# A change to a kernel

A Trainium2 kernel in Tile. Each change is traced through the code before it is run; then its result is given, and at the end why.

## The inputs

From the reference program:

~~~python
D_MODEL = 1024
BATCH = 1
SEQ = 2048
DEPTH = 1
GRID_W = 64
CTX_LEN = 256
HG_DIM = 128
HG_WIDTH = D_MODEL // 2
HG_HEADS = HG_WIDTH // HG_DIM
MLP_WIDTH = D_MODEL - HG_WIDTH
MLP_HEADS = 4
MLP_DIM = MLP_WIDTH // MLP_HEADS
MLP_CHUNK = 128
SCAN_CHUNK = 32
MIX_WIDTH = HG_WIDTH + MLP_WIDTH
PROJ_WIDTH = 5 * HG_WIDTH + 2 * MLP_WIDTH
D_FF = 2816
CONV_W = 3
EPS = 1e-6
kernel_name = "hybrid_hgrn2_gmlp_dit_prefix"
_drawn_inputs = setup_inputs
def setup_inputs(seed: int = 0) -> dict:
    key = jax.random.key(seed)
    ks = jax.random.split(key, 22)
    nrm = jax.random.normal
    L, D, F = DEPTH, D_MODEL, D_FF
    return {
        "x": nrm(ks[0], (BATCH, SEQ, D), jnp.float32),
        "c": nrm(ks[1], (BATCH, D), jnp.float32),
        "ctx": nrm(ks[2], (BATCH, CTX_LEN, D), jnp.float32),
        "c_ctx": nrm(ks[3], (D,), jnp.float32),
        "w_ada": nrm(ks[4], (L, D, 6 * D), jnp.float32) * (0.5 * D ** -0.5),
        "b_ada": nrm(ks[5], (L, 6 * D), jnp.float32) * 0.02,
        "norm_mix": 1.0 + 0.1 * nrm(ks[6], (L, D), jnp.float32),
        "norm_ffn": 1.0 + 0.1 * nrm(ks[7], (L, D), jnp.float32),
        "w_in": nrm(ks[8], (L, D, PROJ_WIDTH), jnp.float32) * D ** -0.5,
        "lb_logits_fwd": nrm(ks[9], (L, HG_WIDTH), jnp.float32),
        "lb_logits_bwd": nrm(ks[10], (L, HG_WIDTH), jnp.float32),
        "hg_norm": 1.0 + 0.1 * nrm(ks[11], (L, HG_WIDTH), jnp.float32),
        "sgu_norm_g": 1.0 + 0.1 * nrm(ks[12], (L, MLP_WIDTH), jnp.float32),
        "sgu_norm_b": 0.02 * nrm(ks[13], (L, MLP_WIDTH), jnp.float32),
        "w_spatial": nrm(ks[14], (L, MLP_HEADS, MLP_CHUNK, MLP_CHUNK), jnp.float32) * MLP_CHUNK ** -0.5,
        "b_spatial": 1.0 + 0.1 * nrm(ks[15], (L, MLP_HEADS, MLP_CHUNK), jnp.float32),
        "w_out": nrm(ks[16], (L, MIX_WIDTH, D), jnp.float32) * MIX_WIDTH ** -0.5,
        "w_up": nrm(ks[17], (L, D, 2 * F), jnp.float32) * D ** -0.5,
        "conv_w": nrm(ks[18], (L, CONV_W, CONV_W, F), jnp.float32) / CONV_W,
        "conv_b": 0.02 * nrm(ks[19], (L, F), jnp.float32),
        "w_down": nrm(ks[20], (L, F, D), jnp.float32) * F ** -0.5,
        "norm_final": 1.0 + 0.1 * nrm(ks[21], (D,), jnp.float32),
    }
def setup_inputs(seed=0):
    import zlib
    import numpy as np
    out = dict(_drawn_inputs(seed))
    spreads = {}
    factors = {'ctx': 200.0,
     'c_ctx': 123.725,
     'hg_norm': 3.737,
     'sgu_norm_g': 3.804,
     'sgu_norm_b': 25.181,
     'b_spatial': 3.641,
     'conv_b': 8.0}
    for name, (base, spread) in spreads.items():
        noise = np.random.default_rng([zlib.crc32(name.encode()), seed]).standard_normal(out[name].shape)
        drawn = base * np.exp(spread * noise) if base else spread * noise
        out[name] = __import__('jax').numpy.asarray(drawn.astype(out[name].dtype))
    for name, factor in factors.items():
        out[name] = (out[name] * factor).astype(out[name].dtype)
    return out
~~~

## The kernel

This version passes the check below. Parts that the changes do not touch are left out, as marked.

~~~python
from contextlib import ExitStack
import numpy as np
import concourse.bass as bass
from concourse import mybir
from concourse.masks import make_identity
from concourse._compat import with_exitstack
F32 = mybir.dt.float32
F32R = mybir.dt.float32r
BF16 = mybir.dt.bfloat16
U8 = mybir.dt.uint8
AF = mybir.ActivationFunctionType
ALU = mybir.AluOpType
PSUM = bass.MemoryType.PSUM
DRAM = bass.MemoryType.DRAM
P = 128
D = 1024
NK = D // P
SEQ = 2048
TH = SEQ // 2
NCH = TH // P
CTX = 256
HW = 512
NH = 4
FF = 2816
NF = FF // P
GW = 64
RH = TH // GW
EPS = 1e-6
LV = [1, 2, 4, 8, 16, 32, 64]
AL = 512
def level_masks():
    i = np.arange(P)
    m = []
    for b in LV:
        same = (i[:, None] // (2 * b)) == (i[None, :] // (2 * b))
        opp = (i[:, None] // b) != (i[None, :] // b)
        m.append(same & opp)
    m.append(np.eye(P, dtype=bool))
    return np.ascontiguousarray(np.stack(m, 1).reshape(P, 8 * P).astype(np.float32))
def view(t, off, dims):
    return bass.AP(t.tensor, t.offset + off, [list(t.ap[0])] + [list(d) for d in dims])
class Tensor:
    def __init__(self, engine):
        self.engine, self.t = engine, 0.0
    def matmul(self, out, lhsT, rhs, **kw):
        n = 1
        for _, count in rhs.ap[1:]:
            n *= count
        self.t += n / 2400 + 0.0135 if rhs.dtype == F32R else 2 * max(0.112, n / 1200 + 0.005)
        return self.engine.matmul(out, lhsT, rhs, **kw)
    def transpose(self, out, in_, identity):
        self.t += 0.109
        return self.engine.transpose(out, in_, identity)
@with_exitstack
def tile_trunk(ctx, tc, x, c, cx, c_ctx, w_ada, b_ada, norm_mix, norm_ffn, w_in, hg_norm, sgu_g, sgu_b,
               w_sp, b_sp, w_out, w_up, conv_w, conv_b, w_down, norm_final, masks, out):
    nc = tc.nc
    V, S, G, T = nc.vector, nc.scalar, nc.gpsimd, Tensor(nc.tensor)
    ld = nc.sync.dma_start
    st = nc.sync.dma_start
    pin = tc.keep_in_program_order
    x = x[0]
    w_ada, w_in, w_out, w_up, w_down = w_ada[0], w_in[0], w_out[0], w_up[0], w_down[0]
    cst = ctx.enter_context(tc.tile_pool(name="cst", bufs=1))
    dr = ctx.enter_context(tc.tile_pool(name="dr", bufs=1, space=DRAM))
    ident = cst.tile([P, P], F32, name="ident")
    make_identity(nc, ident)
    ones = cst.tile([P, P], F32, name="ones")
    G.memset(ones, 1.0)
    vec = cst.tile([P, 50], F32, name="vec")
    taps = cst.tile([P, 9 * NF], F32, name="taps")
    mhalf = cst.tile([P, 8], F32, name="mhalf")
    G.memset(mhalf, -0.5)
    nmix, nffn, hgn, sgg, sgb, cvb = (vec[:, 0:8], vec[:, 8:16], vec[:, 16:20], vec[:, 20:24], vec[:, 24:28], vec[:, 28:50])
    a1 = cst.tile([P, 2, 8], F32, name="a1")
    s1 = cst.tile([P, 2, 8], F32, name="s1")
    a2 = cst.tile([P, 8], F32, name="a2")
    s2 = cst.tile([P, 8], F32, name="s2")
    cs2 = cst.tile([P, 8, 2], F32, name="cs2")
    g_d = dr.tile([2, D], F32, name="g_d")
    oT_d = [dr.tile([P, NK, TH], F32, name=f"oT{hh}") for hh in range(2)]
    xh_d = dr.tile([P, NK, TH], F32, name="xh_d")
    xl_d = dr.tile([P, NK, TH], F32, name="xl_d")
    wo_d = dr.tile([P, NK, 2, D], F32, name="wo_d")
    xn_d = [dr.tile([P, D], F32, name=f"xn{i}") for i in range(2 * NCH)]
    def rstd(pool, ss, n, scale, bias=EPS):
        r = pool.tile([P, 8], F32, tag="rs", name="rs")
        G.tensor_scalar(out=r[:, :n], in0=ss, scalar1=scale, scalar2=bias, op0=ALU.mult, op1=ALU.add)
        r2 = pool.tile([P, 8], F32, tag="rs2", name="rs2")
        G.tensor_tensor(out=r2[:, :n], in0=r[:, :n], in1=mhalf[:, :n], op=ALU.pow)
        return r2
    def split(hi, lo, raw, eng=None, keep=lambda i: i):
        keep(S.copy(hi, raw))
        (eng or G).tensor_sub(lo, raw, hi.bitcast(F32))
    def mm3(ps, lhi, llo, rhi, rlo, first, last):
        T.matmul(ps, lhi, rhi, start=first, stop=False)
        T.matmul(ps, lhi, rlo, start=False, stop=False)
        T.matmul(ps, llo, rhi, start=False, stop=last)
    class Pump:
        def __init__(self):
            self.tasks, self.soon, self.at = [], [], 0.0
        def add(self, g):
            self.tasks.append(g)
        def later(self, fn, wait):
            self.soon.append((T.t + wait, fn))
        def step(self):
            while self.tasks:
                try:
                    wait = next(self.tasks[0])
                except StopIteration:
                    self.tasks.pop(0)
                    continue
                self.at = T.t + wait
                return
        def slot(self):
            due = [fn for at, fn in self.soon if at <= T.t]
            self.soon = [e for e in self.soon if e[0] > T.t]
            for fn in due:
                fn()
            if self.tasks and T.t >= self.at:
                self.step()
        def drain(self):
            while self.tasks:
                self.step()
        def flush(self):
            while self.soon:
                todo, self.soon = self.soon, []
                for _, fn in todo:
                    fn()
    hg_q, bg_q = Pump(), Pump()
    def slot():
        hg_q.slot()
        bg_q.slot()
    es1, esh, esk, esw = ExitStack(), ExitStack(), ExitStack(), ExitStack()
    with es1:
        ps = es1.enter_context(tc.tile_pool(name="ps1", bufs=1, space=PSUM, reuse_waits="tile"))
        p1 = es1.enter_context(tc.tile_pool(name="p1", bufs=1, reuse_waits="tile"))
        pm = es1.enter_context(tc.tile_pool(name="pm", bufs=1, reuse_waits="tile"))
        pk = esk.enter_context(tc.tile_pool(name="pk", bufs=1, side="right", reuse_waits="tile"))
        ph = esh.enter_context(tc.tile_pool(name="ph", bufs=1, side="right", reuse_waits="tile"))
        wa = [p1.tile([P, NK, TH], F32, tag=t, name="wa", align_bytes=AL) for t in ("xl", "xh")]
        wsT = pm.tile([P, NH, P], F32, name="wsT")
        rh = pm.tile([P, NH, P], F32, name="rh")
        msk = pm.tile([P, 8, P], U8, name="msk")
        hf = [pm.tile([P, P], F32, name=f"hf{h}") for h in range(NH)]
        hb = [pm.tile([P, P], F32, name=f"hb{h}") for h in range(NH)]
        tb0 = [pm.tile([P, NCH], F32, name=f"tb0_{h}") for h in range(NH)]
        def bank(tag):
            return ps.tile([P, 512], F32, tag=tag, name=tag, bufs={"pj": 3, "sc": 2, "mi": 3}[tag])
        def raw_tile():
            return p1.tile([P, D], F32, tag="raw", name="raw", bufs=3)
        w_n, w_raw, w_free = [0], {}, [0, 1]
        def load_raw(key):
            raw = raw_tile().rearrange("p (k c) -> p k c", c=P)
            ld(raw, w_in[:, key[0]:key[0] + P].rearrange("(k p) c -> p k c", p=P))
            w_raw[key] = raw
        def split_w(key):
            if key not in w_raw:
                load_raw(key)
            raw, at = w_raw.pop(key), w_free.pop(0)
            hi = p1.tile([P, NK, P], F32R, tag=f"whi{at}", name="whi", align_bytes=AL)
            lo = p1.tile([P, NK, P], F32R, tag=f"wlo{at}", name="wlo", align_bytes=AL)
            w_n[0] += 1
            split(hi, lo, raw, V if w_n[0] < 8 or w_n[0] < 20 and w_n[0] % 2 else G)
            return hi, lo, at
        def x_sums():
            return pm.tile([P, 8], F32, tag="xss", name="xss", bufs=2)
        def x_square(xs, ss, i0=0):
            for i, xt in enumerate(xs):
                jk = pm.tile([P, D], BF16, tag="acc", name="xjk")
                S.activation(jk, xt, AF.Square, accum_out=ss[:, i0 + i:i0 + i + 1])
        def x_scale(xs, ss):
            r = rstd(pm, ss[:, :len(xs)], len(xs), 1.0 / D)
            for i, xt in enumerate(xs):
                V.tensor_scalar(out=xt, in0=xt, scalar1=r[:, i:i + 1], scalar2=None, op0=ALU.mult)
        def x_mod(pt, which, k, hi, lo, n, eng):
            fl = pm.tile([P, 512], F32, tag="sig", name="xfl", bufs=2)
            V.tensor_scalar(out=fl[:, :n], in0=pt, scalar1=a1[:, which, k:k + 1], scalar2=s1[:, which, k:k + 1],
                            op0=ALU.mult, op1=ALU.add)
            split(hi, lo, fl[:, :n], eng)
        def rows_of(src, t0, n):
            return [src[(t0 + i) * P:(t0 + i + 1) * P, :] for i in range(n)]
        cc = pm.tile([P, 2, 8], F32, name="cc")
        ld(cc[:, 0, :], c[0].rearrange("(p k) -> p k", k=8))
        ld(cc[:, 1, :], c_ctx.rearrange("(p k) -> p k", k=8))
        sg = pm.tile([P, 2, 8], F32, name="sg")
        S.activation(sg, cc, AF.Sigmoid)
        V.tensor_mul(cs2.rearrange("p k w -> p w k"), cc, sg)
        wv = w_ada.rearrange("(p k) e -> p k e", k=8)
        wts, rows = {}, {}
        pct = [bank("mi"), bank("mi"), bank("mi"), bank("sc")]
        xc = [raw_tile() for i in range(2)]
        acc = ph.tile([P, 2, 512], F32, tag="S", name="acc")
        G.memset(acc, 0.0)
        def load_ada(g, n):
            for q in range(2):
                t = wa[n // 2][:, 4 * (n % 2) + 2 * q:4 * (n % 2) + 2 * q + 2, :]
                wts[g, q] = t.rearrange("p a (b e) -> p (a b) e", e=512)
                ld(wts[g, q], wv[:, 4 * q:4 * q + 4, g * 512:(g + 1) * 512])
        def load_bias(g, tag):
            rows[g] = pm.tile([2, 512], F32, tag=tag, name="rows", bufs=2 if tag == "ot" else 1)
            ld(rows[g], b_ada[0:1, g * 512:(g + 1) * 512].broadcast_to([2, 512]))
        def ada_rows(g):
            pa = bank("pj")
            for k in range(8):
                T.matmul(pa[:2, :], cs2[:, k, :], wts[g, k // 4][:, k % 4, :], start=(k == 0), stop=(k == 7))
            V.tensor_add(rows[g], rows[g], pa[:2, :])
            pv = bank("pj")
            for j in range(4):
                T.transpose(pv[:, 2 * j:2 * j + 2], rows[g][:, j * P:(j + 1) * P], ident[:2, :2])
            put_ada(g, [pv[:, w:8:2] for w in range(2)])
        def put_ada(g, cols):
            sl = slice(4 * (g % 2), 4 * (g % 2) + 4)
            for w in range(2):
                if g < 2:
                    V.tensor_copy(s1[:, w, sl], cols[w])
                else:
                    V.scalar_tensor_tensor(out=a1[:, w, sl], in0=cols[w], scalar=1.0, in1=nmix[:, sl],
                                           op0=ALU.add, op1=ALU.mult)
        chl = pk.tile([P, NK, CTX], F32R, tag="F", name="ch", align_bytes=AL)
        cll = ph.tile([P, NK, CTX], F32R, tag="Q", name="cl", align_bytes=AL)
        def ctx_mod(k):
            x_mod(pct[k // 2][:, (k % 2) * 256:(k % 2) * 256 + 256], 1, k, chl[:, k, :], cll[:, k, :], CTX,
                  V if k % 2 else G)
        load_ada(2, 0)
        for i in range(2):
            ld(xc[i], cx[0][i * P:(i + 1) * P, :])
        load_bias(2, "ot")
        for w in range(2):
            ld(acc[0:1, w, :], b_ada[0:1, 0:512])
        load_ada(0, 1)
        vr = pm.tile([50, P], F32, tag="gu", name="vr", bufs=2)
        for a, n, r0 in ((norm_mix[0], 8, 0), (norm_ffn[0], 8, 8), (hg_norm[0], 4, 16), (sgu_g[0], 4, 20),
                         (sgu_b[0], 4, 24), (conv_b[0], 22, 28)):
            ld(vr[r0:r0 + n, :], a.rearrange("(r p) -> r p", p=P))
        load_ada(1, 2)
        load_bias(1, "ot")
        load_raw((0, CTX))
        load_ada(3, 3)
        load_bias(3, "acc")
        nxt = {}
        pv = bank("sc")
        T.transpose(pv[:, :50], vr, ident[:50, :50])
        V.tensor_copy(vec, pv[:, :50])
        ada_rows(2)
        ss = x_sums()
        x_square(xc, ss)
        x_scale(xc, ss)
        for k in range(NK):
            for i in range(2):
                o = (k % 2) * 256 + i * P
                T.transpose(pct[k // 2][:, o:o + P], xc[i][:, k * P:(k + 1) * P], ident)
        for k in range(8):
            for w in range(2):
                V.scalar_tensor_tensor(out=acc[:, w, :], in0=wts[0, k // 4][:, k % 4, :], scalar=cs2[:, k, w:w + 1],
                                       in1=acc[:, w, :], op0=ALU.mult, op1=ALU.add)
        nxt[0, CTX] = split_w((0, CTX))
        load_raw((HW, CTX))
        load_raw((2 * HW, CTX))
        xg = [ph.tile([P, D], F32, tag=t, name="xg", bufs=2) for t in ("vt", "vt", "sgt", "sgt")]
        x_rows = [x[i * P:(i + 1) * P, :] for i in range(2 * NCH)]
        for i in range(4):
            ld(xg[i], x_rows[i])
        ada_rows(1)
        pz = bank("pj")
        for w in range(2):
            for j in range(4):
                o = 2 * (4 * w + j)
                T.matmul(pz[:, o:o + 2], acc[:, w, j * P:(j + 1) * P], ones[:, :2], start=True, stop=True)
        put_ada(0, [pz[:, 8 * w:8 * w + 8:2] for w in range(2)])
        for k in range(4):
            ctx_mod(k)
        nxt[HW, CTX] = split_w((HW, CTX))
        ada_rows(3)
        for k in range(4, NK):
            ctx_mod(k)
        xl = p1.tile([P, NK, TH], F32R, tag="xl", name="xl", align_bytes=AL)
        xh = p1.tile([P, NK, TH], F32R, tag="xh", name="xh", align_bytes=AL)
        def x_first(g0, xs):
            for k in range(NK):
                pt = bank("mi")
                for i in range(4):
                    T.transpose(pt[:, i * P:(i + 1) * P], xs[i][:, k * P:(k + 1) * P], ident)
                sl = slice(g0 * P, g0 * P + 512)
                x_mod(pt, 0, k, xh[:, k, sl], xl[:, k, sl], 512, V if k % 2 else G)
                if k % 2:
                    yield 1.6
        done = set()
        def x_start():
            xk = [pk.tile([P, 2, D], F32, tag="K", name="xk", bufs=2, align_bytes=AL) for i in range(2)]
            xs = [xk[i // 2][:, i % 2, :] for i in range(4)]
            ss, ss2 = x_sums(), x_sums()
            for q in range(2):
                x_square(xg[2 * q:2 * q + 2], ss, 2 * q)
                for i in range(2 * q, 2 * q + 2):
                    ld(xs[i], x_rows[4 + i])
                if q:
                    x_scale(xg, ss)
                yield 2.0
            for i, w in enumerate(x_first(0, xg)):
                if i in (1, 2):
                    x_square(xs[2 * i - 2:2 * i], ss2, 2 * i - 2)
                if i == 3:
                    x_scale(xs, ss2)
                yield w
            done.add("x0a")
            yield 3.0
            yield from x_first(4, xs)
        def x_second():
            xk = pk.tile([P, 2, D], F32, tag="K", name="xk2", bufs=2, align_bytes=AL)
            sp = pk.tile([P, 4, 512], F32R, tag="K", name="sp", bufs=2, align_bytes=AL)
            xs = [xk[:, 0, :], xk[:, 1, :]]
            n = 0
            for g in range(0, NCH, 2):
                for i in range(2):
                    ld(xs[i], x_rows[NCH + g + i])
                yield 6.0
                ss = x_sums()
                x_square(xs, ss)
                x_scale(xs, ss)
                yield 6.0
                for k in range(0, NK, 2):
                    pt = bank("mi")
                    for kk in range(2):
                        for i in range(2):
# ... lines 326 to 335 left out
        def misc():
            for l in range(0, 8, 4):
                mf = pm.tile([P, 4, P], F32, tag="gu", name="mf", bufs=2)
# ... lines 339 to 341 left out
            wsr = pm.tile([P, NH, P], F32, tag="nt", name="wsr", bufs=2)
            ld(wsr, w_sp[0].rearrange("h p q -> p h q"))
            bsb = pm.tile([P, NH, P], F32, tag="nt", name="bsb", bufs=2)
# ... lines 345 to 358 left out
        def conv_taps():
            cw = conv_w[0].rearrange("a b (f p) -> (a b f) p", p=P)
            for i in range(2):
                tr = pm.tile([99, P], F32, tag="nt", name="tr", bufs=2)
                ld(tr, cw[i * 99:(i + 1) * 99, :])
                yield 5.0
                pv = bank("mi")
                T.transpose(pv[:, :99], tr, ident[:99, :99])
                V.tensor_copy(taps[:, i * 99:(i + 1) * 99], pv[:, :99])
        def level_update(arr, W, B, tot, kk):
            n = W // (2 * B)
            nb = W // B
            o = view(arr, 0, [[2 * B, n], [W + B, 2], [1, B]])
            if kk:
                t = view(tot, nb + 1, [[2, n], [-(nb + 1), 2], [0, B]])
            else:
                t = view(tot, 1, [[2, n], [nb - 1, 2], [0, B]])
            V.tensor_mul(o, o, t)
        def next_tot(tot, W, B):
            nb = W // B
            od = B in (1, 4, 16, 64)
            t2 = ph.tile([P, 2 * (W // (2 if od else 4))], F32, tag=f"T{int(od)}", name="tot")
            t2 = t2[:, :nb].rearrange("p (d n) -> p d n", d=2)
            V.tensor_mul(t2, tot[:, :, 0::2], tot[:, :, 1::2])
            return t2
        def run_banks(banks, peek=None):
            keys = [(b[0], b[2]) for b in banks]
            tail = [(peek, 512)] if peek is not None else []
            for i, (col, n0, n, sink, pre) in enumerate(banks):
# ... lines 388 to 407 left out
                if keys[i] not in keys[i + 1:]:
                    w_free.append(nxt.pop(keys[i])[2])
        def tile_banks(col, sink, W=TH, pre=None):
            return [(col, n0, min(512, W), sink, pre if n0 == 0 else None) for n0 in range(0, W, 512)]
        def sink_gate(F, K, d_t, d_k):
            def f(n0, n, pj):
                S.activation(F[:, d_t, n0:n0 + n], pj, AF.Sigmoid)
                S.activation(K[:, d_k, n0:n0 + n], pj, AF.Sigmoid, scale=-1.0)
            return f
        def sink_gate_x(F, K, d_t, d_k):
            def f(n0, n, pj):
                S.activation(F[:, d_t, n0:n0 + n], pj, AF.Sigmoid)
                if d_k == 0:
                    o = view(K, n0, [[2, n // 2], [TH + 1, 2]])
                else:
                    o = view(K, n0 + TH, [[2, n // 2], [1 - TH, 2]])
                S.activation(o, pj.rearrange("p (m h) -> p m h", h=2), AF.Sigmoid, scale=-1.0)
            return f
        def level_keys(K, B, tot):
            W, nb = TH, TH // B
            K2 = pk.tile([P, 2, W], F32, tag="K", name="K2", bufs=2, align_bytes=AL)
# ... lines 429 to 445 left out
        def sink_v(vt):
            def f(n0, n, pj):
                vc = pm.tile([P, 512], F32, tag="vv", name="vv", bufs=2)
                S.copy(vc[:, :n], pj)
                def g():
                    pt = bank("mi")
                    for i in range(n // P):
                        T.transpose(pt[:, i * P:(i + 1) * P], vc[:, i * P:(i + 1) * P], ident)
                    S.copy(vt[:, n0:n0 + n], pt[:, :n])
                hg_q.later(g, 2.2)
            return f
        def ctx_state(h, F, K, vt):
# ... lines 458 to 467 left out
            kt = ph.tile([P, 512], F32, tag="on", name="ckt", bufs=2)
# ... lines 469 to 475 left out
            for d, dst in ((0, hf[h]), (1, hb[h])):
                a, b = (0, 1) if d == 0 else (1, 0)
                t = ph.tile([P, P], F32, tag="cdh", name="cdh", bufs=2)
# ... lines 479 to 482 left out
        def need(q, what):
            while what not in done:
                assert q.tasks
                q.step()
        def marked(g, what):
            yield from g
            done.add(what)
        cS = ph.tile([P, 4, CTX], F32, tag="S", name="cS")
        cf = ph.tile([P, NCH + 1, P], F32, tag="fs", name="cf")
        cb = ph.tile([P, NCH + 1, P], F32, tag="bst", name="cb")
# ... lines 493 to 500 left out
            def pre(h=h):
                if h >= 2:
                    need(hg_q, ("ctx", h - 2))
                if h:
                    F, K, vt = sets[(h - 1) % 2]
                    hg_q.add(marked(ctx_state(h - 1, F, K, vt), ("ctx", h - 1)))
# ... lines 507 to 510 left out
        def ctx_last():
            hg_q.add(marked(ctx_state(NH - 1, *sets[1]), ("ctx", NH - 1)))
        qb_d = [dr.tile([P, TH], F32, name=f"qb{h}") for h in range(NH)]
        op_d = [dr.tile([P, TH], F32, name=f"op{h}") for h in range(NH)]
        dh_d = [dr.tile([P, TH], F32, name=f"dh{h}") for h in range(NH)]
        sg_d = [dr.tile([P, TH], F32, name=f"sg{h}") for h in range(NH)]
        def sgu(hh, h):
            z, u = {}, {}
            def both(n0):
                if n0 in z and n0 in u:
                    zt = z.pop(n0)
                    G.tensor_mul(zt, zt, u.pop(n0))
                    st(oT_d[hh][:, 4 + h, n0:n0 + 512], zt)
            def su(n0, n, pj):
                u[n0] = pm.tile([P, 512], F32, tag="gu", name="gu", bufs=2)
                S.activation(u[n0], pj, AF.Gelu)
                both(n0)
            def sv(n0, n, pj):
                gv = pm.tile([P, 512], F32, tag="vv", name="gv", bufs=2)
                S.activation(gv, pj, AF.Gelu)
                def ln():
# ... lines 532 to 534 left out
                    bs = pm.tile([P, 4, 6], F32, tag="bs", name="bs", bufs=2)
                    mv = pm.tile([P, 4, 2], F32, tag="mv", name="mv", bufs=2)
# ... lines 537 to 540 left out
                    nt = pm.tile([P, 512], F32, tag="nt", name="nt", bufs=2)
# ... lines 542 to 544 left out
                    def mix():
                        pz = bank("mi")
                        for i in range(4):
                            T.matmul(pz[:, i * P:(i + 1) * P], nt[:, i * P:(i + 1) * P], wsT[:, h, :],
                                     start=True, stop=True)
                        V.scalar_tensor_tensor(out=nt.rearrange("p (c q) -> p c q", q=P),
                                               in0=pz.rearrange("p (c q) -> p c q", q=P), scalar=sgg[:, h:h + 1],
                                               in1=view(rh, h * P, [[0, 4], [1, P]]), op0=ALU.mult, op1=ALU.add)
                        z[n0] = nt
                        both(n0)
# ... lines 555 to 557 left out
        def o_norm(o):
            ss = ph.tile([P, 4], F32, tag="oss", name="oss", bufs=2)
            for i in range(4):
                jk = ph.tile([P, P], BF16, tag="ojk", name="ojk", bufs=2)
                S.activation(jk, o[:, i * P:(i + 1) * P], AF.Square, accum_out=ss[:, i:i + 1])
            r = rstd(ph, ss, 4, 1.0 / P)
            on = ph.tile([P, 512], F32, tag="on", name="on", bufs=2)
            V.tensor_mul(on.rearrange("p (c q) -> p c q", q=P), o.rearrange("p (c q) -> p c q", q=P),
                         view(r, 0, [[1, 4], [0, P]]))
            return on
        def o_gate(hh, h, g0, on, sg):
            pt = bank("mi")
            for i in range(4):
                T.transpose(pt[:, i * P:(i + 1) * P], on[:, i * P:(i + 1) * P], ident)
            ot = pm.tile([P, 512], F32, tag="ot", name="ot", bufs=2)
            V.scalar_tensor_tensor(out=ot, in0=pt, scalar=hgn[:, h:h + 1], in1=sg[:, g0:g0 + 512],
                                   op0=ALU.mult, op1=ALU.mult)
            st(oT_d[hh][:, h, g0:g0 + 512], ot)
# ... lines 576 to 588 left out
        def hg(hh, h, F, K, qs, vt, sgt):
            kd = ph.tile([P, TH], F32, tag="T1", name="kd")
            G.tensor_add(kd, K[:, 0, :], K[:, 1, :])
            Q = ph.tile([P, 2, TH], F32, tag="Q", name="Q", align_bytes=AL)
# ... lines 593 to 595 left out
            sc = ph.tile([P, NCH, P], F32, tag="S", name="sc")
# ... lines 597 to 605 left out
            for l, B in enumerate(LV):
# ... lines 607 to 619 left out
                K = level_keys(K, B, tot)
# ... lines 621 to 624 left out
            kt = pk.tile([P, 2, TH], F32, tag="K", name="kt", bufs=2, align_bytes=AL)
# ... lines 626 to 636 left out
            fs = ph.tile([P, NCH + 1, P], F32, tag="fs", name="fs")
            bs_ = ph.tile([P, NCH + 1, P], F32, tag="bst", name="bs_")
# ... lines 639 to 658 left out
            for g in range(0, NCH, 4):
# ... lines 660 to 670 left out
                else:
                    ot = pm.tile([P, 512], F32, tag="ot", name="op", bufs=2)
# ... lines 673 to 681 left out
        def wo_load(t):
            ld(t.bitcast(F32), wo_d[:, len(wo)])
            wo.append(t)
        def wo_early(tag):
            wo_load(pk.tile([P, 2, D], F32R, tag=tag, name="wo", bufs=2 if tag == "K" else 1, align_bytes=AL))
        def deferred(h):
            t = ph.tile([P, 2, TH], F32, tag="Q", name="Qb", align_bytes=AL)
            Qb, sgt = t[:, 0, :], t[:, 1, :]
            op = ph.tile([P, TH], F32, tag="S", name="op")
            bs_ = ph.tile([P, NCH + 1, P], F32, tag="bst", name="bs2")
# ... lines 692 to 712 left out
        def ada_block(e):
            col = 2 * D + e * 512
            acc = pm.tile([P, 512], F32, tag="acc", name="acc")
# ... lines 716 to 727 left out
            if e in (0, 1, 6, 7):
                T.matmul(pa[:1, :], ones[:, :1], acc, start=True, stop=True)
                gr = pm.tile([P, 512], F32, tag="ot", name="gr", bufs=2)
# ... lines 731 to 741 left out
        def w_out_ops():
            for k in range(NK):
                for n in range(2):
# ... lines 745 to 750 left out
                    hi = pm.tile([P, 512], F32, tag="acc", name="wo_hi")
# ... lines 752 to 756 left out
        def silu(dst, scale):
            def f(n0, n, pj):
                t = pm.tile([P, 512], F32, tag="sig", name="sig", bufs=2)
                S.activation(t, pj, AF.Sigmoid)
                V.scalar_tensor_tensor(out=dst[:, n0:n0 + n], in0=pj, scalar=scale, in1=t, op0=ALU.mult, op1=ALU.mult)
            return f
        def head(hh, h):
# ... lines 764 to 766 left out
            def pre_v():
                if before[0] >= 0:
                    need(hg_q, (before[0], before[1], "end"))
                t["sgt"] = ph.tile([P, TH], F32, tag="sgt", name="sgt", bufs=2)
                t["vt"] = ph.tile([P, TH], F32, tag="vt", name="vt", bufs=2)
            def pre_q():
                if prev[0] >= 0:
                    need(hg_q, (prev[0], prev[1], "diag"))
                t["qs"] = ph.tile([P, TH], F32, tag="qs", name="qs")
            def pre_g():
                if prev[0] >= 0:
                    need(hg_q, (prev[0], prev[1], "keys"))
                else:
                    need(bg_q, "x1")
                    for e in range(8):
                        bg_q.add(ada_block(e))
                    bg_q.add(w_out_ops())
                    bg_q.add(conv_taps())
                t["F"] = pk.tile([P, 2, TH], F32, tag="F", name="F", align_bytes=AL)
                t["K"] = pk.tile([P, 2, TH], F32, tag="K", name="K", bufs=2, align_bytes=AL)
            def post():
                hg_q.add(marked(hg(hh, h, t["F"], t["K"], t["qs"], t["vt"], t["sgt"]), (hh, h, "end")))
                if hh == 1:
                    hg_q.add(deferred(h))
            front = tile_banks(4 * HW + h * P, lambda: silu(t["sgt"], 1.0), TH, pre_v)
            front += tile_banks(2 * HW + h * P, lambda: sink_v(t["vt"]))
            front += tile_banks(3 * HW + h * P, lambda: silu(t["qs"], float(P) ** -0.5), TH, pre_q)
# ... lines 794 to 796 left out
        def sgu_banks(hh, h):
            t = {}
            def pre():
                need(bg_q, "misc")
                t["s"] = sgu(hh, h)
            cu, cv = 5 * HW + h * P, 6 * HW + h * P
            return tile_banks(cv, lambda: t["s"][1], TH, pre) + tile_banks(cu, lambda: t["s"][0])
        def with_post(banks, post):
            col, n0, n, sink, pre = banks[0]
            def both():
                post()
                if pre is not None:
                    pre()
            return [(col, n0, n, sink, both)] + banks[1:]
# ... lines 811 to 821 left out
        def sgu_part(hh, h, which):
            if (hh, h) not in half_s:
                half_s[hh, h] = sgu_banks(hh, h)
            return half_s[hh, h][:2] if which == "v" else half_s[hh, h][2:]
# ... lines 826 to 852 left out
        def open_wo():
# ... lines 854 to 856 left out
            pw = esw.enter_context(tc.tile_pool(name="pw", bufs=1, side="right", reuse_waits="tile"))
            first_o.append(lambda: pw.tile([P, 2, NK, P], F32R, tag="o", name="o", align_bytes=AL))
            early = len(wo)
            def load():
                raw = raw_tile().rearrange("p (k c) -> p k c", c=P)
                ld(raw, oT_d[0][:, :, 0:P])
                for k in range(early, NK):
                    wo_load(pw.tile([P, 2, D], F32R, name=f"wo{k}", align_bytes=AL))
                yield 17.0
                o = first_o[0]()
                split(o[:, 0], o[:, 1], raw, V, pin)
                first_o.append(o)
                yield 0.0
# ... lines 870 to 872 left out
        def wo_hook():
            if pre0 is not None:
                pre0()
            nxt[seq[-1][0], 512] = split_w((seq[-1][0], 512))
            open_wo()
# ... lines 878 to 882 left out
    pb = ctx.enter_context(tc.tile_pool(name="pb", bufs=1, reuse_waits="tile"))
    px = esx.enter_context(tc.tile_pool(name="px", bufs=1, reuse_waits="tile"))
    ps2 = esp.enter_context(tc.tile_pool(name="ps2", bufs=1, space=PSUM, reuse_waits="tile"))
    NR = 4
    xah = pb.tile([P, NR, 4, 512], F32R, tag="xah", name="xah", align_bytes=AL)
    xal = pb.tile([P, NR - 1, 4, 512], F32R, tag="xal", name="xal", align_bytes=AL)
    def ubank():
        return ps2.tile([P, 512], F32, tag="up", name="up", bufs=4)
    def dbank():
        return ps2.tile([P, 2, 512], F32, tag="dn", name="dn", bufs=2)
    def a_tiles():
        return tuple(px.tile([P, 4, P], F32R, tag=w, name=w, bufs=4, align_bytes=AL) for w in ("Ah", "Al"))
    def v_tile():
        return px.tile([P, TH + GW], F32, tag="cv", name="cv", bufs=3)
    def c_tile():
        return px.tile([P, NK, P], F32R, tag="fl", name="fl", bufs=2, align_bytes=AL)
    def raw_tile2(j):
        return px.tile([P, 4, 2 * P], F32, tag=f"raw{j}", name="raw")
    class Unit:
        def __init__(self, hh, kind, p, slots):
            self.slots = slots
            self.hh, self.kind, self.f = hh, kind, 2 * p
            self.raw, self.A, self.s2 = [], {}, None
        def load_half(self, k):
            col = self.f * P + (FF if self.kind == "g" else 0)
            raw = raw_tile2(self.slots[k])
            ld(raw, w_up[k * 512:(k + 1) * 512, col:col + 2 * P].rearrange("(k p) c -> p k c", p=P))
            self.raw.append(raw)
        def load(self):
            for k in range(2):
                self.load_half(k)
        def prep(self, i):
# ... lines 915 to 918 left out
            if i == 1:
                self.s2 = (c_tile()[:, :4, :].bitcast(F32) if self.slots[0] == 1 else
                           px.tile([P, 4, P], F32, tag="s1", name="s2"))
# ... lines 922 to 940 left out
        at = first[n] if n < 2 else [14 * (n // 2) + 2 * i + 3 * (n % 2) for i in range(7)]
        prods += [(at[i], u, i) for i in range(7)]
    prods = [(u, i) for _, u, i in sorted(prods, key=lambda t: t[0])]
    LOOK = 3
# ... lines 945 to 949 left out
    yd = [dr.tile([P, 2, 7, 4, 512], F32, name=f"yd{hh}") for hh in range(2)]
    def prep(n):
        if n < len(prods):
            prods[n][0].prep(prods[n][1])
            if n in raw_at:
                raw_at[n]()
    with tc.tile_pool(name="po", bufs=1, reuse_waits="tile") as po:
        def second_norm(hh, g0, xs, ss, bank_, first, step):
# ... lines 958 to 962 left out
            for k in range(4):
# ... lines 964 to 977 left out
                hi = px.tile([P, 7, P], F32R, tag="yst", name="yst", bufs=2, align_bytes=AL)
# ... lines 979 to 988 left out
        tiles = [(0, g) for g in range(NCH)] + [(1, g) for g in range(NCH)]
        nt_ = len(tiles)
        def fetch_o(t):
            hh, g = tiles[t]
            raw = raw_tile2(2 * (t % 2 == 0)).rearrange("p a b -> p (a b)").rearrange("p (k c) -> p k c", c=P)
            ld(raw, oT_d[hh][:, :, g * P:(g + 1) * P])
            return raw
        def split_o(t, raw):
            o = po.tile([P, 2, NK, P], F32R, tag="o", name="o", align_bytes=AL) if t % 2 else first_o[0]()
            split(o[:, 0], o[:, 1], raw, V, pin)
            return o
        def fetch_x(t):
            xt = raw_tile2(2 if t == nt_ - 1 else 1 + 2 * (t % 2))
            ld(xt.rearrange("p a b -> p (a b)"), x[t * P:(t + 1) * P, :])
            return xt.rearrange("p a b -> p (a b)")
# ... lines 1004 to 1006 left out
        xs = []
        for t, (hh, g) in enumerate(tiles):
            if g % 2 == 0:
                ss = px.tile([P, 2], F32, tag="ss", name="ss", bufs=2)
# ... lines 1011 to 1045 left out
    gs_d = [dr.tile([P, 2, GW], F32, name=f"gs{f}") for f in range(NF)]
    as_d = [dr.tile([P, GW], F32, name=f"as{f}") for f in range(NF)]
    m_d = [dr.tile([P, SEQ], F32, name=f"m{f}") for f in range(NF)]
    pf = esx.enter_context(tc.tile_pool(name="pf", bufs=1, reuse_waits="tile"))
    B = [[xah[:, i] if i < NR else None, xal[:, i] if i < NR - 1 else None] for i in range(7)]
    far = [(i, w) for i in range(7) for w in range(2) if B[i][w] is None]
    for i, w in far:
        B[i][w] = pf.tile([P, 4, 512], F32R, name=f"y{'hl'[w]}{i}", align_bytes=AL if (i, w) == far[0] else None)
    def load_b(hh, i, w):
        ld(B[i][w].bitcast(F32), yd[hh][:, w, i])
    for i, w in far:
        load_b(0, i, w)
    RW = GW + 2
    gp = [pf.tile([P, RH + 2, RW], F32, name=f"gp{i}") for i in range(4)]
# ... lines 1060 to 1062 left out
    def g_rows(hh, f, n2):
        return view(gp[f % 4], (1 + 2 * n2) * RW + 1, [[4 * RW, 4], [RW, 2], [1, GW]])
    def v_cols(hh, f, n2):
        return view(vals[hh, f], hh * GW + n2 * P, [[2 * P, 4], [1, P]])
    vals, work, tapped = {}, [], set()
    out_v, back = [0], []
    def edge(hh, f):
        e = edges[:, f % 4]
        if hh:
            ld(e[:, 0, :], gs_d[f][:, 1, :])
            ld(e[:, 1, :], as_d[f])
        return e
# ... lines 1075 to 1105 left out
    def conv_step():
        while work:
            for w in work[:2]:
                try:
                    if next(w) != "full":
                        return True
                except StopIteration:
                    work.remove(w)
                    break
            else:
                return False
        return False
    def need(which, key):
        while key not in which:
            if not conv_step():
                back.pop(0)
                out_v[0] -= 1
    def put_m(hh, f):
        vt = vals[hh, f]
        if hh == 0:
            st(m_d[f][:, :TH - GW], vt[:, :TH - GW])
            st(as_d[f], vt[:, TH - GW:TH])
        else:
            st(m_d[f][:, TH - GW:], vt)
        back.append(now[0] + 6)
    def quad(p, kind):
        return p.rearrange("p (j c) -> p j c", c=P) if kind == "a" else p.rearrange("p (j r c) -> p j r c", r=2, c=GW)
    def after(u, i, p):
        hh, f, kind = u.hh, u.f, u.kind
        if i == 0:
            t = pf.tile([P, 2 * 512], F32, tag="keep", name="keep", bufs=2)
# ... lines 1137 to 1145 left out
        c, n2, add = {1: (0, 0, u.u), 4: (1, 1, u.u3), 5: (0, 1, u.u3), 6: (1, 0, u.u)}[i]
# ... lines 1147 to 1172 left out
    NX = NR + NR - 1
    def wd_tile(f):
        if f in (0, NR):
            tag, n = ("xah", NR) if f == 0 else ("xal", NR - 1)
            t = pb.tile([P, n, 2, D], F32R, tag=tag, name="wd_" + tag, align_bytes=AL)
            for i in range(n):
                wd[f + i] = t[:, i, 0, :], t[:, i, 1, :]
        elif f >= NX:
            wd[f] = tuple(pd_.tile([P, D], F32R, name=f"w{w}{f}") for w in "hl")
        return wd[f]
    def load_w(f, raw):
        ld(raw, w_down[f * P:(f + 1) * P, :])
        raws["w", f] = raw
    def load_m(tg, f, raw):
        ld(raw, m_d[f][:, tg * 512:(tg + 1) * 512])
        raws[tg, f] = raw
    def cast_w(f):
        raw = raws.pop(("w", f))
        V.tensor_mul(raw, raw, g2[0])
        split(*wd_tile(f), raw, V)
    def cast_m(tg, f, hi, lo):
        split(hi, lo, raws.pop((tg, f)), V)
        ms[tg, f] = hi, lo
    def down(pds, i, tg, f, halves=(0, 1)):
        m, w = ms[tg, f], wd[f]
        for n in halves:
            mm3(pds[i][:, n, :], m[0][:, i * P:(i + 1) * P], m[1][:, i * P:(i + 1) * P],
                w[0][:, n * 512:(n + 1) * 512], w[1][:, n * 512:(n + 1) * 512], f == 0, f == NF - 1)
# ... lines 1201 to 1205 left out
    NP = len(prods)
# ... lines 1207 to 1211 left out
    for n, (u, i) in enumerate(prods):
# ... lines 1213 to 1217 left out
        hi, lo = u.A[i]
# ... lines 1219 to 1223 left out
        if n == 12:
            edges = px.tile([P, 7, P], F32R, tag="yst", name="edges", bufs=2, align_bytes=AL).bitcast(F32)
# ... lines 1226 to 1245 left out
    ps3 = ctx.enter_context(tc.tile_pool(name="ps3", bufs=1, space=PSUM, reuse_waits="tile"))
    def groups():
        return [ps3.tile([P, 2, 512], F32, tag="dn", name="dn", bufs=4) for i in range(4)]
# ... lines 1249 to 1253 left out
    pd_ = ctx.enter_context(tc.tile_pool(name="pd", bufs=1, reuse_waits="tile"))
    def row_tile():
        return pd_.tile([P, D], F32, tag="xt", name="xt", bufs=3)
    def vec_tile(src):
        t = pd_.tile([P, D], F32, tag="vb", name="vb")
        ld(t, src.broadcast_to([P, D]))
        return t
    seq = [(tg, f) for tg in range(4) for f in range(NF)]
    def load(n):
        if n < len(seq):
            tg, f = seq[n]
            if tg == 0:
                load_w(f, row_tile())
            load_m(tg, f, pd_.tile([P, 512], F32, tag="mr", name="mr", bufs=2))
    def cast(n):
        if n < len(seq):
            tg, f = seq[n]
            if tg == 0:
                cast_w(f)
            cast_m(tg, f, *(pd_.tile([P, 512], F32R, tag=t, name=t, bufs=2) for t in ("mh", "ml")))
    xts = {}
    def residual(ti, halves=None):
        xts[ti] = halves or [row_tile()]
        w = D // len(xts[ti])
        for j, t in enumerate(xts[ti]):
            ld(t, xn_d[ti][:, j * w:j * w + w])
    def finish(ti, pd):
        xt = xts.pop(ti)
        ss = pd_.tile([P, 2], F32, tag="ss", name="ss", bufs=3)
# ... lines 1283 to 1309 left out
    for n in range(3, len(seq)):
        tg, f = seq[n]
        if f == NF - 1 and tg == 3:
            residual(15, [pd_.tile([P, 512], F32, tag="mr", name="mr", bufs=2) for i in range(2)])
# ... lines 1314 to 1354 left out
_INS = ["x", "c", "ctx", "c_ctx", "w_ada", "b_ada", "norm_mix", "norm_ffn", "w_in", "hg_norm", "sgu_norm_g", "sgu_norm_b",
        "w_spatial", "b_spatial", "w_out", "w_up", "conv_w", "conv_b", "w_down", "norm_final"]
def kernel(**inputs):
# ... lines 1358 to 1363 left out
    args = [nc.dram_tensor(n, a.shape, mybir.dt.from_np(a.dtype), kind="ExternalInput").ap() for n, a in arrays.items()]
    out = nc.dram_tensor("out_0_dram", (1, SEQ, D), F32, kind="ExternalOutput").ap()
# ... lines 1366 to 1370 left out
~~~

## The check

Each version is built for the chip and then run in the instruction-level simulator with its race detector on. The run must end, and the outputs must be finite and agree with the reference within bounds. A version can fail by a data race, a semaphore race, a deadlock, NaN or inf, wrong values, a read of memory that it has not written, or a refusal by the build. The simulator fills memory that was never written with NaN and refuses most reads of bytes that still belong to an earlier tile. Tile gives a tile its slot at its first write; tiles of one tag take their slots in the order in which the code first writes them, while other ready work may be reordered; a deadlock over slots is found when the kernel is built.

## Change 1, to the kernel above

~~~diff
--- before.py
+++ after.py
@@ -154,14 +154,14 @@
             raw = raw_tile().rearrange("p (k c) -> p k c", c=P)
             ld(raw, w_in[:, key[0]:key[0] + P].rearrange("(k p) c -> p k c", p=P))
             w_raw[key] = raw
-        def split_w(key):
+        def split_w(key, eng=None):
             if key not in w_raw:
                 load_raw(key)
             raw, at = w_raw.pop(key), w_free.pop(0)
             hi = p1.tile([P, NK, P], F32R, tag=f"whi{at}", name="whi", align_bytes=AL)
             lo = p1.tile([P, NK, P], F32R, tag=f"wlo{at}", name="wlo", align_bytes=AL)
             w_n[0] += 1
-            split(hi, lo, raw, V if w_n[0] < 8 or w_n[0] < 20 and w_n[0] % 2 else G)
+            split(hi, lo, raw, eng or (V if w_n[0] < 8 or w_n[0] < 20 and w_n[0] % 2 else G))
             return hi, lo, at
         def x_sums():
             return pm.tile([P, 8], F32, tag="xss", name="xss", bufs=2)
@@ -184,31 +184,36 @@
         ld(cc[:, 0, :], c[0].rearrange("(p k) -> p k", k=8))
         ld(cc[:, 1, :], c_ctx.rearrange("(p k) -> p k", k=8))
         sg = pm.tile([P, 2, 8], F32, name="sg")
-        S.activation(sg, cc, AF.Sigmoid)
-        V.tensor_mul(cs2.rearrange("p k w -> p w k"), cc, sg)
         wv = w_ada.rearrange("(p k) e -> p k e", k=8)
-        wts, rows = {}, {}
+        wts, rows, pa, nxt = {}, {}, {}, {}
         pct = [bank("mi"), bank("mi"), bank("mi"), bank("sc")]
         xc = [raw_tile() for i in range(2)]
         acc = ph.tile([P, 2, 512], F32, tag="S", name="acc")
         G.memset(acc, 0.0)
-        def load_ada(g, n):
-            for q in range(2):
-                t = wa[n // 2][:, 4 * (n % 2) + 2 * q:4 * (n % 2) + 2 * q + 2, :]
+        def load_ada(g, qs=(0, 1)):
+            for q in (qs,) if isinstance(qs, int) else qs:
+                t = wa[g // 2][:, 4 * (g % 2) + 2 * q:4 * (g % 2) + 2 * q + 2, :]
                 wts[g, q] = t.rearrange("p a (b e) -> p (a b) e", e=512)
                 ld(wts[g, q], wv[:, 4 * q:4 * q + 4, g * 512:(g + 1) * 512])
         def load_bias(g, tag):
-            rows[g] = pm.tile([2, 512], F32, tag=tag, name="rows", bufs=2 if tag == "ot" else 1)
+            rows[g] = pm.tile([2, 512], F32, tag=tag, name="rows", bufs=2)
             ld(rows[g], b_ada[0:1, g * 512:(g + 1) * 512].broadcast_to([2, 512]))
-        def ada_rows(g):
-            pa = bank("pj")
-            for k in range(8):
-                T.matmul(pa[:2, :], cs2[:, k, :], wts[g, k // 4][:, k % 4, :], start=(k == 0), stop=(k == 7))
-            V.tensor_add(rows[g], rows[g], pa[:2, :])
+        def ada_products(g, q):
+            if q == 0:
+                pa[g] = bank("pj")
+            for k in range(4 * q, 4 * q + 4):
+                T.matmul(pa[g][:2, :], cs2[:, k, :], wts[g, q][:, k % 4, :], start=(k == 0), stop=(k == 7))
+        def ada_columns(g):
+            V.tensor_add(rows[g], rows[g], pa.pop(g)[:2, :])
             pv = bank("pj")
             for j in range(4):
                 T.transpose(pv[:, 2 * j:2 * j + 2], rows[g][:, j * P:(j + 1) * P], ident[:2, :2])
             put_ada(g, [pv[:, w:8:2] for w in range(2)])
+        def ada_sums(k0, k1):
+            for k in range(k0, k1):
+                for w in range(2):
+                    V.scalar_tensor_tensor(out=acc[:, w, :], in0=wts[1, k // 4][:, k % 4, :], scalar=cs2[:, k, w:w + 1],
+                                           in1=acc[:, w, :], op0=ALU.mult, op1=ALU.add)
         def put_ada(g, cols):
             sl = slice(4 * (g % 2), 4 * (g % 2) + 4)
             for w in range(2):
@@ -219,61 +224,70 @@
                                            op0=ALU.add, op1=ALU.mult)
         chl = pk.tile([P, NK, CTX], F32R, tag="F", name="ch", align_bytes=AL)
         cll = ph.tile([P, NK, CTX], F32R, tag="Q", name="cl", align_bytes=AL)
-        def ctx_mod(k):
-            x_mod(pct[k // 2][:, (k % 2) * 256:(k % 2) * 256 + 256], 1, k, chl[:, k, :], cll[:, k, :], CTX,
-                  V if k % 2 else G)
-        load_ada(2, 0)
-        for i in range(2):
-            ld(xc[i], cx[0][i * P:(i + 1) * P, :])
-        load_bias(2, "ot")
-        for w in range(2):
-            ld(acc[0:1, w, :], b_ada[0:1, 0:512])
-        load_ada(0, 1)
-        vr = pm.tile([50, P], F32, tag="gu", name="vr", bufs=2)
-        for a, n, r0 in ((norm_mix[0], 8, 0), (norm_ffn[0], 8, 8), (hg_norm[0], 4, 16), (sgu_g[0], 4, 20),
-                         (sgu_b[0], 4, 24), (conv_b[0], 22, 28)):
-            ld(vr[r0:r0 + n, :], a.rearrange("(r p) -> r p", p=P))
-        load_ada(1, 2)
-        load_bias(1, "ot")
-        load_raw((0, CTX))
-        load_ada(3, 3)
-        load_bias(3, "acc")
-        nxt = {}
-        pv = bank("sc")
-        T.transpose(pv[:, :50], vr, ident[:50, :50])
-        V.tensor_copy(vec, pv[:, :50])
-        ada_rows(2)
-        ss = x_sums()
-        x_square(xc, ss)
-        x_scale(xc, ss)
-        for k in range(NK):
-            for i in range(2):
-                o = (k % 2) * 256 + i * P
-                T.transpose(pct[k // 2][:, o:o + P], xc[i][:, k * P:(k + 1) * P], ident)
-        for k in range(8):
-            for w in range(2):
-                V.scalar_tensor_tensor(out=acc[:, w, :], in0=wts[0, k // 4][:, k % 4, :], scalar=cs2[:, k, w:w + 1],
-                                       in1=acc[:, w, :], op0=ALU.mult, op1=ALU.add)
-        nxt[0, CTX] = split_w((0, CTX))
-        load_raw((HW, CTX))
-        load_raw((2 * HW, CTX))
+        def ctx_mod(k, eng):
+            x_mod(pct[k // 2][:, (k % 2) * 256:(k % 2) * 256 + 256], 1, k, chl[:, k, :], cll[:, k, :], CTX, eng)
         xg = [ph.tile([P, D], F32, tag=t, name="xg", bufs=2) for t in ("vt", "vt", "sgt", "sgt")]
         x_rows = [x[i * P:(i + 1) * P, :] for i in range(2 * NCH)]
-        for i in range(4):
-            ld(xg[i], x_rows[i])
-        ada_rows(1)
-        pz = bank("pj")
-        for w in range(2):
-            for j in range(4):
-                o = 2 * (4 * w + j)
-                T.matmul(pz[:, o:o + 2], acc[:, w, j * P:(j + 1) * P], ones[:, :2], start=True, stop=True)
-        put_ada(0, [pz[:, 8 * w:8 * w + 8:2] for w in range(2)])
-        for k in range(4):
-            ctx_mod(k)
-        nxt[HW, CTX] = split_w((HW, CTX))
-        ada_rows(3)
-        for k in range(4, NK):
-            ctx_mod(k)
+        with tc.manual_schedule():
+            load_ada(2)
+            for i in range(2):
+                ld(xc[i], cx[0][i * P:(i + 1) * P, :])
+            vr = pm.tile([50, P], F32, tag="gu", name="vr", bufs=2)
+            for a, n, r0 in ((norm_mix[0], 8, 0), (norm_ffn[0], 8, 8), (hg_norm[0], 4, 16), (sgu_g[0], 4, 20),
+                             (sgu_b[0], 4, 24), (conv_b[0], 22, 28)):
+                S.dma_start(vr[r0:r0 + n, :], a.rearrange("(r p) -> r p", p=P))
+            load_bias(2, "ot")
+            for q in range(2):
+                load_ada(0, q)
+                load_ada(1, q)
+            load_bias(0, "ot")
+            for w in range(2):
+                ld(acc[0:1, w, :], b_ada[0:1, 512:1024])
+            load_bias(3, "vv")
+            load_ada(3)
+            load_raw((0, CTX))
+            S.activation(sg, cc, AF.Sigmoid)
+            V.tensor_mul(cs2.rearrange("p k w -> p w k"), cc, sg)
+            ss = x_sums()
+            x_square(xc, ss)
+            ada_products(2, 0)
+            pv = bank("sc")
+            T.transpose(pv[:, :50], vr, ident[:50, :50])
+            V.tensor_copy(vec, pv[:, :50])
+            ada_products(2, 1)
+            ada_columns(2)
+            x_scale(xc, ss)
+            ada_sums(0, 4)
+            ada_products(0, 0)
+            for k in range(NK):
+                for i in range(2):
+                    o = (k % 2) * 256 + i * P
+                    T.transpose(pct[k // 2][:, o:o + P], xc[i][:, k * P:(k + 1) * P], ident)
+            load_raw((HW, CTX))
+            ada_products(0, 1)
+            ada_columns(0)
+            ada_sums(4, 5)
+            for k in range(4):
+                ctx_mod(k, G)
+                if k == 1:
+                    ada_sums(5, 6)
+            ada_products(3, 0)
+            load_raw((2 * HW, CTX))
+            for i in range(4):
+                ld(xg[i], x_rows[i])
+            ada_sums(6, 8)
+            nxt[0, CTX] = split_w((0, CTX), G)
+            ada_products(3, 1)
+            pz = bank("pj")
+            for w in range(2):
+                for j in range(4):
+                    o = 2 * (4 * w + j)
+                    T.matmul(pz[:, o:o + 2], acc[:, w, j * P:(j + 1) * P], ones[:, :2], start=True, stop=True)
+            ada_columns(3)
+            put_ada(1, [pz[:, 8 * w:8 * w + 8:2] for w in range(2)])
+            for k in range(4, NK):
+                ctx_mod(k, V)
+            nxt[HW, CTX] = split_w((HW, CTX), V)
         xl = p1.tile([P, NK, TH], F32R, tag="xl", name="xl", align_bytes=AL)
         xh = p1.tile([P, NK, TH], F32R, tag="xh", name="xh", align_bytes=AL)
         def x_first(g0, xs):
@@ -293,7 +307,7 @@
             for q in range(2):
                 x_square(xg[2 * q:2 * q + 2], ss, 2 * q)
                 for i in range(2 * q, 2 * q + 2):
-                    ld(xs[i], x_rows[4 + i])
+                    pin(ld(xs[i], x_rows[4 + i]))
                 if q:
                     x_scale(xg, ss)
                 yield 2.0
~~~

### Trace

1. The diff, hunk by hunk:
   - `split_w(key, eng=None)`: the engine for `lo` may be chosen by the caller. Tags `whi{at}`, `wlo{at}`.
   - The Sigmoid and the `cs2` product move down. `pa` becomes a dict and `nxt` is created earlier.
   - `load_ada(g, qs)`: placement becomes `wa[g // 2]`, sub-blocks `4*(g%2)+2q`.
   - `load_bias`: always `bufs=2`. Group 3 goes to tag `vv` instead of `acc`.
   - `ada_rows` splits into `ada_products(g, q)` and `ada_columns(g)`. `ada_sums` now reads `wts[1, ...]`.
   - `ctx_mod(k, eng)`: engine argument.
   - The setup runs under `tc.manual_schedule()`. `vr` loads move to `S.dma_start`. Group 0 goes through TensorE and group 1 through `acc`.
   - `x_start`: its loads are wrapped in `pin(...)`.

2. `load_ada` placement. g=0: q=0 gives `wa[0][:, 0:2, :]`, q=1 gives `2:4`. g=1: `4:6`, `6:8`. g=2: `wa[1]` `0:2`, `2:4`. g=3: `wa[1]` `4:6`, `6:8`. These eight pieces are disjoint. Each is [P,2,1024], rearranged with e=512 to [P,4,512], which matches `wv[:, 4*q:4*q+4, ...]`. `(qs,) if isinstance(qs, int)` serves `load_ada(0, q)`, and the default tuple serves `load_ada(2)`. All four groups are loaded before any product of theirs in the code.

3. Are groups 0 and 1 swapped consistently? The bias row is now `b_ada[0:1, 512:1024]`, which is group 1. `ada_sums` uses `wts[1, k // 4][:, k % 4, :]`. The calls cover (0,4), (4,5), (5,6), (6,8), so k=0..7 once each. The ones-matmul sums 128 partitions, and the bias sits only on partition 0 over a memset of 0. `put_ada(1, ...)` writes `s1[:, w, 4:8]` from `pz[:, 8w:8w+8:2]`, where column 2*(4w+j) is block j. Group 0 takes `rows[0]` with `load_bias(0, "ot")` and writes `s1[:, w, 0:4]`. The swap is complete.

4. Are `a1` and `s1` written before `ctx_mod` reads them? For k=0..3 it needs `a1[:,1,0:4]` (group 2, `ada_columns(2)`) and `s1[:,1,0:4]` (group 0, `ada_columns(0)`). Both stand above `ctx_mod(k, G)`. For k=4..7 it needs group 3 and group 1; `ada_columns(3)` and `put_ada(1, ...)` stand just above that loop. Groups 2 and 3 also read `nmix` from `vec`, which `V.tensor_copy(vec, pv[:, :50])` writes before `ada_columns(2)`. `cs2` is written before `ada_products(2, 0)` and `ada_sums(0, 4)`.

5. PSUM tag `pj`, three slots, in order of first write:
   - pa2 in slot 0, pv2 in 1, pa0 in 2.
   - pv0 in 0: pa2 was last read by the add in `ada_columns(2)`, earlier.
   - pa3 in 1: pv2 was read by `put_ada(2)`, earlier.
   - pz in 2: pa0 was read by the add in `ada_columns(0)`, earlier.
   - pv3 in 0: pv0 was read by `put_ada(0)`, earlier.

   Every reuse waits only on something earlier in the code, so a fixed program order makes no cycle here.

6. Does splitting an accumulation group lose its partial sum? The Trainium skill (PSUM) says `first_mm` clears the written bits of the whole bank × quadrants. Between (2,0) and (2,1) TensorE writes only `pv` in `sc`. Between (0,0) and (0,1) it writes the `pct` banks in `mi` and `sc`. Between (3,0) and (3,1) it writes nothing. No other `start=True` reaches the open bank, and `start=(k == 0)` fires only in q=0. In `pz`, each matmul is a finished group on its own two columns, and cleared bits leave the data in place.

7. Tags `mi` and `sc`. `pv` is the first `sc` tile written and `pct[3]` the second, so two slots suffice. `pct[0..2]` take the three `mi` slots. No further `mi` bank is asked for until `x_first`, after all `ctx_mod` reads in the code. Could VectorE read a bank while TensorE writes it? The `pct` transposes all precede `ctx_mod`, and the dependence on each tile orders them.

8. Tag `raw`, three slots. xc[0], xc[1] and the raw of (0, CTX) fill them. `load_raw((HW, CTX))` needs xc[0]'s slot; its last reader is a transpose above it. `load_raw((2 * HW, CTX))` takes xc[1]'s, released likewise. Could the sync queue block behind the first of these while TensorE waits for a later load? TensorE up to those transposes needs groups 2 and 0 q=0, `vr`, `rows[2]`, and scaled `xc`; all are issued before the blocking load, with `vr` on another queue. `load_raw((2 * HW, CTX))` and the `xg` loads need nothing from below them.

9. Engine order under the fixed schedule. ScalarE: six DMAs, Sigmoid, two squares, copies. VectorE: `cs2`, `vec`, group 2 add and puts, scale, sums. GpSimd: acc memset, rstd ops, four subtractions, the `lo` split of (0, CTX). The rstd needs both squares, and those need the `xc` loads only. The `acc` load waits for the memset, which has no input. No engine waits on an item further down another engine's list.

10. Tag `sig`, two slots. `ctx_mod(2, G)` writes the slot of k=0 once the ScalarE copy and GpSimd subtraction of k=0 are over; both are earlier. Is the new engine legal? `tensor_sub(lo, raw, hi)` touches only SBUF: `fl` is an SBUF copy of the PSUM data, so GpSimd never sees PSUM.

11. `rows[3]` under `vv`: [2,512] fp32 inside tiles of [P,512] at `bufs=2`, as `vc` and `gv` use it. `ot` holds rows 2 and 0 in two slots. `acc` in `pm` now serves only the two `xjk` tiles here, both ScalarE writes. No space grows.

12. `vr` on the ScalarE queue: the skill (DMA) makes ACT a HWDGE issuer, and a plain fp32 copy is allowed there. Rows 0-7, 8-15, 16-19, 20-23, 24-27, 28-49 cover all 50 before the transpose `vr, ident[:50, :50]`. The queue does not order completion, but Tile gives the transpose a wait on each load.

13. Names. `pa` as a dict could shadow a name in `ada_block`. Its `pa[:1, :]` formerly could not come from `ada_rows`, where `pa` was local, so it has its own binding. `w_free` gives 0 for (0, CTX) and 1 for (HW, CTX), as before. `w_raw` holds (2*HW, CTX) for later use. The engine threshold on `w_n` keeps its count, as both calls still increment it.

14. `wa` under `xl`/`xh` against the later `xl`, `xh`: the last readers are `ada_sums(6, 8)` and `ada_products(3, 1)`, above any `x_first` write. `xg` is loaded before `x_start` squares it.

15. `pin(ld(xs[i], ...))`. `split` already applies `keep(S.copy(...))` with `pin`, so it takes a returned instruction. Could holding a `K` load in place block a slot? Both `xk` tiles are still first written in the same code order; pinning only restrains reordering. `sets`, `run_banks` and `x_second` are partly left out, so other `K` users at that point are not traced.

16. Weighing. No fault was found. The riskiest new access is the split accumulation in `pa[0]` across the sixteen `pct` transposes. It closes on `pa[g] = bank("pj")`, which keeps it in a bank none of them writes. The fixed order of `tc.manual_schedule()` is the other risk, and steps 5, 8 and 9 find every wait pointing upward. What remains is the builder's handling of that block. A pass is expected.

Verdict before the run: it passes the check (chance of passing: 86 in 100).

### Result

The version passed the check.

## Why change 1 passed

A near version deadlocked:

~~~text
DeadlockException: Deadlock detected!
Tile xjk_180 (needed by I-181, InstActivation from kernel.py::171) is waiting for a slot of tag 'acc' of pool 'pm' (bufs=1); all of that tag's slots are held by rows_171.
Tile raw_239 (needed by I-240, InstDMACopy from kernel.py::155) is waiting for a slot of tag 'raw' (without tag= or offset=, a tile's tag is its name) of pool 'p1' (bufs=3); all of that tag's slots are held by raw_138, raw_139, raw_175.
If the tiles on a line above must be live at the same time, raise bufs= for their tag or give some of them another tag.
  line 1380, in kernel: with _tile.TileContext(nc) as tc:
~~~

From that version to this one:

~~~diff
--- before.py
+++ after.py
@@ -197,5 +197,5 @@
                 ld(wts[g, q], wv[:, 4 * q:4 * q + 4, g * 512:(g + 1) * 512])
         def load_bias(g, tag):
-            rows[g] = pm.tile([2, 512], F32, tag=tag, name="rows", bufs=2 if tag == "ot" else 1)
+            rows[g] = pm.tile([2, 512], F32, tag=tag, name="rows", bufs=2)
             ld(rows[g], b_ada[0:1, g * 512:(g + 1) * 512].broadcast_to([2, 512]))
         def ada_products(g, q):
@@ -203,5 +203,5 @@
                 pa[g] = bank("pj")
             for k in range(4 * q, 4 * q + 4):
-                pin(T.matmul(pa[g][:2, :], cs2[:, k, :], wts[g, q][:, k % 4, :], start=(k == 0), stop=(k == 7)))
+                T.matmul(pa[g][:2, :], cs2[:, k, :], wts[g, q][:, k % 4, :], start=(k == 0), stop=(k == 7))
         def ada_columns(g):
             V.tensor_add(rows[g], rows[g], pa.pop(g)[:2, :])
@@ -213,6 +213,6 @@
             for k in range(k0, k1):
                 for w in range(2):
-                    pin(V.scalar_tensor_tensor(out=acc[:, w, :], in0=wts[1, k // 4][:, k % 4, :], scalar=cs2[:, k, w:w + 1],
-                                               in1=acc[:, w, :], op0=ALU.mult, op1=ALU.add))
+                    V.scalar_tensor_tensor(out=acc[:, w, :], in0=wts[1, k // 4][:, k % 4, :], scalar=cs2[:, k, w:w + 1],
+                                           in1=acc[:, w, :], op0=ALU.mult, op1=ALU.add)
         def put_ada(g, cols):
             sl = slice(4 * (g % 2), 4 * (g % 2) + 4)
@@ -229,5 +229,5 @@
         xg = [ph.tile([P, D], F32, tag=t, name="xg", bufs=2) for t in ("vt", "vt", "sgt", "sgt")]
         x_rows = [x[i * P:(i + 1) * P, :] for i in range(2 * NCH)]
-        with tc.manual_schedule(engines={mybir.EngineType.Activation, mybir.EngineType.Pool, mybir.EngineType.SP}):
+        with tc.manual_schedule():
             load_ada(2)
             for i in range(2):
@@ -244,5 +244,5 @@
             for w in range(2):
                 ld(acc[0:1, w, :], b_ada[0:1, 512:1024])
-            load_bias(3, "acc")
+            load_bias(3, "vv")
             load_ada(3)
             load_raw((0, CTX))
~~~

The easiest place to break was the one-slot tag `acc` of `pm`. `x_square` takes it for `xjk`, and the passing version's fixed order puts `x_square(xc, ss)` far above `ada_columns(3)`. `load_bias(3, "vv")` keeps group 3's row out of that tag.

The near version had `load_bias(3, "acc")`, first written before the squares. Its message says this: `xjk_180` waits for `acc`, held by `rows_171`. That row is freed only after `ada_columns(3)`, which needs group 3's products. In the code those stand below the `pct` transposes, which need scaled `xc`, hence the squares. The pins on the products likely closed the cycle; the message names the slots, not the edges. `raw_239`, likely `load_raw((HW, CTX))`, waits for the same transposes to free `xc`, a consequence.

The original also used `acc` for this row, but without the fixed order or the pins, so group 3 could finish first. Under `tc.manual_schedule()` for all engines, `acc` would likely deadlock too (not run).

The rule, from the message and the code: a slot's holder must be freeable without the work that waits for it. `vv` has `bufs=2`, matching the new `load_bias`.

On a chip. No chip run of this version is shown, and a pass in the simulator leaves that open.

The trace in hindsight. Steps 8, 9 and 11 together decided it: fixed order with every wait pointing upward, and `rows[3]` in `vv`. Step 11 stated the key fact, "`acc` in `pm` now serves only the two `xjk` tiles here", yet treated it as a space matter and never asked what the old tag would do under the fixed order. Step 9 said the squares "need the `xc` loads only"; that holds for their inputs but leaves out the single `acc` slot. In the passing version the first square finds that slot free, and the second waits only for the first, which stands above it on ScalarE, so the step's conclusion stands. Step 16 ranked `pa[0]` as riskiest instead. Step 13's separate binding for `ada_block` and step 15's effect of the pinned loads rested on left-out lines or inference; the pass settles both for the checker.

To carry over. When a block is moved from free to fixed program order, list each tag, the one-slot tags first, and check that the last use of a slot's holder, read or write, stands above the first write of the tile that takes that slot, counting scratch outputs such as `xjk`.
